# A change to a kernel

A Trainium2 kernel in raw Bass for eight cores. Each change is traced through the code before it is run; then its result is given, and at the end why.

## The reference

~~~python
import jax, jax.numpy as jnp
from jax import lax
import numpy as np
D_MODEL = 1024
BATCH = 32
SEQ = 2048
DEPTH = 2
HEAD_DIM = 64
N_Q_HEADS = 16
N_KV_HEADS = 4
GQA_GROUP = N_Q_HEADS // N_KV_HEADS
ATTN_WIDTH = N_Q_HEADS * HEAD_DIM
KV_WIDTH = N_KV_HEADS * HEAD_DIM
WINDOW = 128
BLOCK = WINDOW
CONV_WIDTH = D_MODEL
CONV_K = 3
D_FF = 4 * D_MODEL
RMS_EPS = 1e-6
NEG_INF = -1e30
IN_SPLIT_SIZES = (ATTN_WIDTH, KV_WIDTH, KV_WIDTH, CONV_WIDTH, CONV_WIDTH, CONV_WIDTH, D_MODEL, D_MODEL)
IN_COLS = sum(IN_SPLIT_SIZES)
kernel_name = "hybrid_swa_sink_alibi_shortconv_gated_block"
def rmsnorm(x, g):
    xf = x.astype(jnp.float32)
    y = xf * lax.rsqrt(jnp.mean(xf * xf, axis=-1, keepdims=True) + RMS_EPS)
    return (y * g.astype(jnp.float32)).astype(x.dtype)
def alibi_slopes():
    h = np.arange(1, N_Q_HEADS + 1, dtype=np.float32)
    return jnp.asarray(np.power(np.float32(2.0), -8.0 * h / N_Q_HEADS), dtype=jnp.float32)
def sliding_window_sink_attention(q, k, v, sinks):
    B, S = q.shape[0], q.shape[1]
    nblk = S // BLOCK
    qb = q.reshape(B, nblk, BLOCK, N_KV_HEADS, GQA_GROUP, HEAD_DIM)
    kb = k.reshape(B, nblk, BLOCK, N_KV_HEADS, HEAD_DIM)
    vb = v.reshape(B, nblk, BLOCK, N_KV_HEADS, HEAD_DIM)
    pad = ((0, 0), (1, 0), (0, 0), (0, 0), (0, 0))
    k_band = jnp.concatenate([jnp.pad(kb[:, :-1], pad), kb], axis=2)
    v_band = jnp.concatenate([jnp.pad(vb[:, :-1], pad), vb], axis=2)
    qb = jnp.moveaxis(qb, 1, 0)
    k_band = jnp.moveaxis(k_band, 1, 0)
    v_band = jnp.moveaxis(v_band, 1, 0)
    r = jnp.arange(BLOCK)[:, None]
    j = jnp.arange(2 * BLOCK)[None, :]
    dist = BLOCK + r - j
    in_window = (dist >= 0) & (dist < WINDOW)
    slopes = alibi_slopes().reshape(N_KV_HEADS, GQA_GROUP)
    bias = -slopes[:, :, None, None] * dist.astype(jnp.float32)[None, None]
    sink = sinks.astype(jnp.float32).reshape(1, N_KV_HEADS, GQA_GROUP, 1, 1)
    scale = HEAD_DIM ** -0.5
    def one_block(args):
        qi, ki, vi, i = args
        s = jnp.einsum('bqhgd,bkhd->bhgqk', qi, ki, preferred_element_type=jnp.float32) * scale + bias
        valid = in_window & ((i - 1) * BLOCK + j >= 0)
        s = jnp.where(valid, s, NEG_INF)
        m = jnp.maximum(jnp.max(s, axis=-1, keepdims=True), sink)
        p = jnp.exp(s - m)
        denom = jnp.sum(p, axis=-1, keepdims=True) + jnp.exp(sink - m)
        return jnp.einsum('bhgqk,bkhd->bqhgd', (p / denom).astype(vi.dtype), vi)
    out = lax.map(one_block, (qb, k_band, v_band, jnp.arange(nblk)))
    return jnp.moveaxis(out, 0, 1).reshape(B, S, ATTN_WIDTH)
def gated_short_conv(b_gate, c_gate, u, conv_w, conv_b):
    y = c_gate * u
    z = lax.conv_general_dilated(
        y, conv_w[:, None, :], window_strides=(1,), padding=[(CONV_K - 1, 0)],
        dimension_numbers=('NWC', 'WIO', 'NWC'), feature_group_count=CONV_WIDTH)
    return b_gate * (z + conv_b)
def setup_inputs(seed: int = 0) -> dict:
    key = jax.random.key(seed)
    ks = jax.random.split(key, 18)
    f32 = jnp.float32
    nrm = lambda k, shape, s: jax.random.normal(k, shape, f32) * s
    return {
        "x": nrm(ks[0], (BATCH, SEQ, D_MODEL), 1.0),
        "g_mix": 1.0 + nrm(ks[1], (DEPTH, D_MODEL), 0.02),
        "w_in": nrm(ks[2], (DEPTH, D_MODEL, IN_COLS), D_MODEL ** -0.5),
        "b_gates": nrm(ks[3], (DEPTH, 2 * D_MODEL), 0.02),
        "sinks": nrm(ks[4], (DEPTH, N_Q_HEADS), 1.0),
        "w_attn_out": nrm(ks[5], (DEPTH, ATTN_WIDTH, D_MODEL), ATTN_WIDTH ** -0.5),
        "conv_w": nrm(ks[6], (DEPTH, CONV_K, CONV_WIDTH), CONV_K ** -0.5),
        "conv_b": nrm(ks[7], (DEPTH, CONV_WIDTH), 0.02),
        "w_conv_out": nrm(ks[8], (DEPTH, CONV_WIDTH, D_MODEL), CONV_WIDTH ** -0.5),
        "w_o": nrm(ks[9], (DEPTH, D_MODEL, D_MODEL), D_MODEL ** -0.5),
        "g_mlp": 1.0 + nrm(ks[10], (DEPTH, D_MODEL), 0.02),
        "w_up": nrm(ks[11], (DEPTH, D_MODEL, D_FF), D_MODEL ** -0.5),
        "w_down": nrm(ks[12], (DEPTH, D_FF, D_MODEL), D_FF ** -0.5),
        "g_final": 1.0 + nrm(ks[13], (D_MODEL,), 0.02),
    }
def reference(x, g_mix, w_in, b_gates, sinks, w_attn_out, conv_w, conv_b, w_conv_out, w_o,
              g_mlp, w_up, w_down, g_final):
    B, S, _ = x.shape
    split_idx = list(np.cumsum(IN_SPLIT_SIZES)[:-1])
    for l in range(DEPTH):
        h = rmsnorm(x, g_mix[l])
        proj = jnp.einsum('bsd,dc->bsc', h, w_in[l])
        q, k, v, cb, cc, cu, ga, gc = jnp.split(proj, split_idx, axis=-1)
        q = q.reshape(B, S, N_Q_HEADS, HEAD_DIM)
        k = k.reshape(B, S, N_KV_HEADS, HEAD_DIM)
        v = v.reshape(B, S, N_KV_HEADS, HEAD_DIM)
        y_attn = jnp.einsum('bse,ed->bsd', sliding_window_sink_attention(q, k, v, sinks[l]), w_attn_out[l])
        y_conv = jnp.einsum('bse,ed->bsd', gated_short_conv(cb, cc, cu, conv_w[l], conv_b[l]), w_conv_out[l])
        gate_a = jax.nn.sigmoid(ga + b_gates[l, :D_MODEL])
        gate_c = jax.nn.sigmoid(gc + b_gates[l, D_MODEL:])
        merged = gate_a * y_attn + gate_c * y_conv
        x = x + jnp.einsum('bsd,de->bse', merged, w_o[l])
        h2 = rmsnorm(x, g_mlp[l])
        u = jnp.square(jax.nn.relu(jnp.einsum('bsd,df->bsf', h2, w_up[l])))
        x = x + jnp.einsum('bsf,fd->bsd', u, w_down[l])
    return rmsnorm(x, g_final)
~~~

## The kernel

This version passes the check below.

~~~python
import numpy as np
import ml_dtypes
import concourse.bass as bass
import concourse.mybir as mybir
from concourse.bass_utils import run_bass_kernel_spmd
F32 = mybir.dt.float32
BF16 = mybir.dt.bfloat16
AF = mybir.ActivationFunctionType
ALU = mybir.AluOpType
D = 1024
KC = 8
T = 512
NBLK = 4
L_FULL = 2
SEQ = 2048
N_CORES = 8
NQH = 16
HD = 64
EPS = 1e-6
NWSLOT = 5
NPSB = 8
SPASS = (1, 2, 0, 1, 2)
XP = 4
WP = 4
TDMA = 3
OQ, OK_, OV, OCB, OCC, OCU, OGA, OGC = 0, 1024, 1280, 1536, 2560, 3584, 4608, 5632
HE = [0, 1, 2, 3, 8, 9, 10, 11]
HO = [4, 5, 6, 7, 12, 13, 14, 15]
def _win_perm():
    cols = []
    for c in range(8):
        cols += list(range(OQ + HE[c] * 64, OQ + HE[c] * 64 + 64))
        cols += list(range(OQ + HO[c] * 64, OQ + HO[c] * 64 + 64))
    cols += list(range(OK_, OK_ + 256))
    cols += list(range(OV, OV + 256))
    for i in range(8):
        cols += list(range(OCC + 128 * i, OCC + 128 * i + 128))
        cols += list(range(OCU + 128 * i, OCU + 128 * i + 128))
        cols += list(range(OCB + 128 * i, OCB + 128 * i + 128))
        cols += list(range(OGC + 128 * i, OGC + 128 * i + 128))
    cols += list(range(OGA, OGA + 1024))
    return np.asarray(cols, dtype=np.int64)
MQ, MKV, MC, MGA = 0, 1024, 1536, 5632
def _tile_catalogue():
    t = [("win", 0, MQ, 512), ("win", 0, MQ + 512, 512), ("win", 0, MKV, 512)]
    t += [("win", 0, MC + 512 * i, 512) for i in range(8)]
    t += [("wco", 0, 512 * jg, 512) for jg in range(2)]
    for jg in range(2):
        t += [("win", 0, MGA + 512 * jg, 512), ("wao", 0, 512 * jg, 512)]
    t += [("wo", 0, 512 * og, 512) for og in range(2)]
    t += [("wup", 0, 512 * fg, 512) for fg in range(8)]
    t += [("wdn", 1024 * kq, 512 * og, 512) for og in range(2) for kq in range(4)]
    return t
T512 = _tile_catalogue()
TIDX = {k: i for i, k in enumerate(T512)}
class Prog:
    ENG = ["pe", "act", "dve", "pool", "sp"]
    def __init__(self):
        self.q = {e: [] for e in self.ENG}
        self.cnt = {}
        self.seen = {e: {} for e in self.ENG}
        self.lastw = {}
        self.readers = {}
    def op(self, eng, fn, reads=(), writes=(), inc=True, dma=None):
        deps = {}
        def add(t):
            if t is None:
                return
            s, v = t
            if v > deps.get(s, 0):
                deps[s] = v
        for r in reads:
            add(self.lastw.get(r))
        for w in writes:
            add(self.lastw.get(w))
            rd = self.readers.get(w)
            if rd:
                for s, v in rd.items():
                    add((s, v))
        waits = []
        seen = self.seen[eng]
        for s, v in deps.items():
            if s == "pe" and eng == "pe":
                continue
            if v > seen.get(s, 0):
                waits.append((s, v))
                seen[s] = v
        if dma is not None:
            self.cnt[dma] = self.cnt.get(dma, 0) + 16
            tok = (dma, self.cnt[dma])
            incspec = (dma, 16)
        elif inc:
            self.cnt[eng] = self.cnt.get(eng, 0) + 1
            tok = (eng, self.cnt[eng])
            incspec = (eng, 1)
        else:
            tok = (eng, self.cnt.get(eng, 0) + 1)
            incspec = None
        self.q[eng].append((waits, fn, incspec))
        for r in reads:
            rd = self.readers.setdefault(r, {})
            if tok[1] > rd.get(tok[0], 0):
                rd[tok[0]] = tok[1]
        for w in writes:
            self.lastw[w] = tok
            self.readers[w] = {}
        return tok
    def final_wait(self, eng, toks):
        waits = []
        for s, v in toks:
            if v > self.seen[eng].get(s, 0):
                waits.append((s, v))
                self.seen[eng][s] = v
        self.q[eng].append((waits, None, None))
    def sem_keys(self):
        return list(self.cnt.keys())
def build_program(ntiles, depth, tiles_per_seq=4, dbg=None):
    nc = bass.Bass("TRN2", target_bir_lowering=False)
    L = depth
    dt = nc.dram_tensor
    N512 = len(T512)
    x_d = dt("x", [ntiles, 128, KC * T], F32, kind="ExternalInput").ap()
    out_d = dt("out", [ntiles, 128, KC * T], F32, kind="ExternalOutput").ap()
    w512_d = dt("w512", [L, N512, 128, KC * 512], F32, kind="ExternalInput").ap()
    NPV = L * 64 + 8
    pvec_d = dt("pvec", [128, NPV], F32, kind="ExternalInput").ap()
    sink_d = dt("sinkb", [128, L * 16], F32, kind="ExternalInput").ap()
    etab_d = dt("etab", [128, 2 * 16 * 128], F32, kind="ExternalInput").ap()
    idb_d = dt("identb", [128, 128], BF16, kind="ExternalInput").ap()
    scr512 = dt("wscr512", [L, N512, 128, KC * 512], BF16, kind="Internal").ap()
    sb = nc.alloc_sbuf_tensor
    big = sb("big", [128, 32, T], BF16)
    xT = sb("xT", [128, 2, KC, T], F32)
    hb = sb("hb", [128, KC, T], BF16)
    mbuf = sb("mbuf", [128, KC, T], F32)
    kT = sb("kT", [128, L, 2, 5 * 128], BF16)
    Vt = sb("Vt", [128, L, 5, 4 * 65], BF16)
    etab = sb("etab_s", [128, 2, 16, 128], F32)
    PT = sb("PT", [128, 4, 1024], BF16)
    sexp = sb("sexp", [128, 4, T], F32)
    ccs = sb("ccs", [128, T], F32)
    yb = sb("yb", [128, 2, T + 2], F32)
    zb = sb("zb", [128, 2, T], F32)
    yh = sb("yh", [128, L, 8, 2], F32)
    attn_n = sb("attn_n", [128, 3, D], BF16)
    den = sb("den", [128, 2, 8], F32)
    rden = sb("rden", [128, 2, 8], F32)
    wk = sb("wk", [128, 5, T], F32)
    ssb = sb("ssb", [128, T], BF16)
    mse = sb("mse", [128, T], F32)
    rst = sb("rst", [128, 3, T], F32)
    wbuf = sb("wbuf", [128, NWSLOT, KC, 512], BF16)
    pvec = sb("pvec_s", [128, NPV], F32)
    hbias = sb("hbias", [128, L, 16], F32)
    sexpk = sb("sinkexp", [128, L * 16], F32)
    epsc = sb("epsc", [128, 1], F32)
    identb = sb("identb_s", [128, 128], BF16)
    ones = sb("ones", [128, 128], BF16)
    psf = nc.alloc_psum_tensor("psf", [128, NPSB, 512], F32)
    P = Prog()
    P.sbuf_left = nc.sbuf_bytes_remaining
    def col(name, l, c):
        base = {"g_mix": 0, "g_mlp": 8, "b_ga": 16, "b_gc": 24, "cw0": 32, "cw1": 40, "cw2": 48, "cb": 56}[name]
        o = l * 64 + base + c
        return pvec[:, o:o + 1]
    def gfin(c):
        o = L * 64 + c
        return pvec[:, o:o + 1]
    PV_, SK_, ET_, ID_, ON_, EP_, HBI_ = [("c", i) for i in range(7)]
    def emit_xload(t, pieces=XP, after=()):
        b = t % 2
        n = KC // pieces
        for p in range(pieces):
            P.op("sp", lambda e, t=t, b=b, p=p, n=n: e.dma_start(
                out=xT[:, b, p * n:(p + 1) * n, :].rearrange("q a n -> q (a n)"),
                in_=x_d[t, :, p * n * T:(p + 1) * n * T]),
                reads=after, writes=[("xT", b, p * n + i) for i in range(n)], dma=("xl", b, p))
    P.op("sp", lambda e: e.dma_start(out=pvec[:], in_=pvec_d), writes=[PV_], dma=("cst", 0))
    emit_xload(0, KC)
    X0 = [("xT", 0, KC - 1)]
    P.op("sp", lambda e: e.dma_start(out=sexpk[:], in_=sink_d), reads=X0, writes=[SK_], dma=("cst", 1))
    P.op("sp", lambda e: e.dma_start(out=identb[:], in_=idb_d), reads=X0, writes=[ID_], dma=("cst", 2))
    P.op("sp", lambda e: e.dma_start(out=etab[:].rearrange("p a h q -> p (a h q)"), in_=etab_d), reads=X0, writes=[ET_], dma=("cst", 3))
    P.q["sp"][-1][0].append((("w", 1), 16))
    P.op("dve", lambda e: e.memset(ones[:], 1.0), writes=[ON_])
    P.op("dve", lambda e: e.memset(epsc[:], EPS), writes=[EP_])
    P.op("dve", lambda e: e.memset(Vt[:], 1.0), writes=[("V", l, s) for l in range(L) for s in range(5)])
    for l in range(L):
        P.op("dve", lambda e, l=l: e.tensor_scalar(hbias[:, l, :], pvec[:, l * 64 + 16:l * 64 + 32], 0.5, None, ALU.mult),
             reads=[PV_], writes=[HBI_])
    wtiles = []
    sp_at = []
    cur = {"t": 0}
    def wget(kind, l, r0, c0, ncol):
        i = len(wtiles)
        slot = i % NWSLOT
        res = ("w", slot)
        rd = dict(P.readers.get(res, {}))
        wtiles.append(((kind, l, r0, c0, ncol), slot, rd, cur["t"]))
        fill = i // NWSLOT + 1
        P.lastw[res] = (res, 16 * fill)
        P.readers[res] = {}
        P.cnt[res] = 16 * fill
        if i == 0:
            for p in range(WP - 1):
                P.lastw[("wf", p)] = (("wf", p), 16)
                P.cnt[("wf", p)] = 16
        sp_at.append(len(P.q["sp"]))
        return slot
    def emit_weight_dmas():
        seen = P.seen["pool"]
        q = P.q["pool"]
        st_cnt = {}
        stored = {}
        stores = []
        def need(s, v, waits):
            if v > seen.get(s, 0):
                waits.append((s, v))
                seen[s] = v
        nth = {}
        for i, ((kind, l, r0, c0, ncol), slot, rd, t_) in enumerate(wtiles):
            idx = TIDX[(kind, r0, c0, ncol)]
            scr = scr512[l, idx]
            srcf = w512_d[l, idx]
            key = (l, idx)
            if key not in nth:
                nth[key] = len(nth)
            fill = i // NWSLOT + 1
            waits = []
            for s, v in rd.items():
                need(s, v, waits)
            if i in (1, 2):
                need(("xl", 0, KC // 2 * i - 1), 16, waits)
            if st_cnt.get(slot, 0):
                need(("ws", slot), st_cnt[slot], waits)
            dst = wbuf[:, slot, :, 0:ncol]
            if key in stored:
                need(stored[key][0], stored[key][1], waits)
                s_ = scr.rearrange("p (kc n) -> p kc n", kc=KC)
            else:
                s_ = srcf.rearrange("p (kc n) -> p kc n", kc=KC)
            np_ = WP if i == 0 else 1
            n_ = KC // np_
            for p in range(np_):
                q.append((waits if p == 0 else [], (lambda e, dst=dst, s_=s_, p=p, n_=n_: e.dma_start(
                    out=dst[:, p * n_:(p + 1) * n_, :], in_=s_[:, p * n_:(p + 1) * n_, :])),
                    (("w", slot) if p == np_ - 1 else ("wf", p), 16)))
            if key not in stored and t_ == (1 if nth[key] < 10 else SPASS[nth[key] % len(SPASS)]):
                st_cnt[slot] = st_cnt.get(slot, 0) + 16
                P.cnt[("ws", slot)] = st_cnt[slot]
                stored[key] = (("ws", slot), st_cnt[slot])
                d_ = scr.rearrange("p (kc n) -> p kc n", kc=KC)
                stores.append((sp_at[max(i - 1, 0)], ([(("w", slot), 16 * fill)], (lambda e, dst=dst, d_=d_: e.dma_start(
                    out=d_, in_=dst)), (("ws", slot), 16))))
        for at, item in reversed(stores):
            P.q["sp"].insert(at, item)
    psstate = {"n": 0, "ring": list(range(NPSB))}
    def psget():
        r = psstate["ring"]
        b = r[psstate["n"] % len(r)]
        psstate["n"] += 1
        return b
    rr = {}
    def ring(name, n):
        v = rr.get(name, 0)
        rr[name] = v + 1
        return v % n
    def mm(b, lhsT, rhs, start, stop, reads, inc):
        P.op("pe", lambda e: e.matmul(psf[:, b, :], lhsT, rhs, start=start, stop=stop),
             reads=reads, writes=[("ps", b)], inc=inc)
    def mm_group(b, slot, c0, src):
        for kc in range(KC):
            ap, res = src(kc)
            mm(b, wbuf[:, slot, kc, c0:c0 + 128], ap, kc == 0, kc == KC - 1, [("w", slot), res], kc == KC - 1)
    def mm_outer(bs, slot, src):
        for kc in range(KC):
            ap, res = src(kc)
            p = kc * WP // KC
            wres = ("wf", p) if len(wtiles) == 1 and p < WP - 1 else ("w", slot)
            for c, b in enumerate(bs):
                mm(b, wbuf[:, slot, kc, c * 128:(c + 1) * 128], ap, kc == 0, kc == KC - 1,
                   [wres, res], kc == KC - 1)
    def bigc(i):
        return big[:, i, :]
    H0, Q0, CV0, AT0 = 0, 8, 16, 24
    def s_hb(kc):
        return hb[:, kc, :], ("hb", kc)
    def s_h0(kc):
        return bigc(H0 + kc), ("big", H0 + kc)
    def s_cv(kc):
        return bigc(CV0 + kc), ("big", CV0 + kc)
    def s_at(kc):
        return bigc(AT0 + kc), ("big", AT0 + kc)
    def stat_chunk(xb, kc):
        acc = sexp[:, 0, :]
        if kc == 0:
            P.op("act", lambda e: e.activation(acc, xT[:, xb, kc, :], AF.Square),
                 reads=[("xT", xb, kc)], writes=[("sx", 0)])
            return
        s = 1 + ring("sq", 3)
        P.op("act", lambda e: e.activation(sexp[:, s, :], xT[:, xb, kc, :], AF.Square),
             reads=[("xT", xb, kc)], writes=[("sx", s)])
        if kc == KC - 1:
            P.op("dve", lambda e: e.tensor_tensor(ssb[:], acc, sexp[:, s, :], ALU.add),
                 reads=[("sx", 0), ("sx", s)], writes=[("ssb",)])
        else:
            P.op("dve", lambda e: e.tensor_tensor(acc, acc, sexp[:, s, :], ALU.add),
                 reads=[("sx", 0), ("sx", s)], writes=[("sx", 0)])
    def stat_mm():
        b = psget()
        mm(b, ones[:], ssb[:], True, True, [ON_, ("ssb",)], True)
        return b
    def stat_fin(b, r, power):
        P.op("act", lambda e: e.activation(mse[:], psf[:, b, :], AF.Ln, bias=epsc[:, 0:1], scale=1.0 / D),
             reads=[("ps", b), EP_], writes=[("mse",)])
        P.op("act", lambda e: e.activation(rst[:, r, :], mse[:], AF.Exp, scale=power),
             reads=[("mse",)], writes=[("rst", r)])
    R1, R2, RF = 0, 1, 2
    def norm_chunk(dst, dres, xb, kc, g, r):
        P.op("dve", lambda e: e.scalar_tensor_tensor(dst, xT[:, xb, kc, :], g, rst[:, r, :], ALU.mult, ALU.mult),
             reads=[("xT", xb, kc), ("rst", r), PV_], writes=[dres])
    def h_ahead(xb, kc):
        norm_chunk(hb[:, kc, :], ("hb", kc), xb, kc, col("g_mix", 0, kc), R1)
    def emit_final(t, pieces):
        xb = t % 2
        for kc in range(KC):
            norm_chunk(xT[:, xb, kc, :], ("xT", xb, kc), xb, kc, gfin(kc), RF)
            if (kc + 1) % (KC // pieces) == 0:
                n = KC // pieces
                k0 = kc + 1 - n
                P.op("sp", lambda e, k0=k0, n=n: e.dma_start(
                    out=out_d[t, :, k0 * T:(k0 + n) * T],
                    in_=xT[:, xb, k0:k0 + n, :].rearrange("q a n -> q (a n)")),
                    reads=[("xT", xb, k0 + i) for i in range(n)], dma=("xo", xb, kc))
    fin = []
    for kc in range(KC):
        P.op("dve", lambda e, kc=kc: e.tensor_scalar(hb[:, kc, :], xT[:, 0, kc, :], col("g_mix", 0, kc), None, ALU.mult),
             reads=[("xT", 0, kc), PV_], writes=[("hb", kc)])
        stat_chunk(0, kc)
    def emit_layer(t, l):
        xb = t % 2
        first = (t % tiles_per_seq == 0)
        last_of_seq = (t % tiles_per_seq == tiles_per_seq - 1)
        late = l > 0 or t == 0
        s_h = s_h0 if late else s_hb
        psstate["ring"] = list(range(NPSB))
        def q_evict(b, c):
            if not late:
                P.op("act", lambda e: e.activation(bigc(Q0 + c), psf[:, b, :], AF.Copy, scale=0.125),
                     reads=[("ps", b)], writes=[("big", Q0 + c)])
            else:
                P.op("dve", lambda e: e.scalar_tensor_tensor(bigc(Q0 + c), psf[:, b, :], 0.125, rst[:, R1, :], ALU.mult, ALU.mult),
                     reads=[("ps", b), ("rst", R1)], writes=[("big", Q0 + c)])
        def h_mix(kc):
            norm_chunk(bigc(H0 + kc), ("big", H0 + kc), xb, kc, col("g_mix", l, kc), R1)
        slot = wget("win", l, 0, MQ, 512)
        bs = [psget() for _ in range(4)]
        mm_outer(bs, slot, s_hb)
        if late:
            stat_fin(stat_mm(), R1, -0.5)
            h_mix(0)
            h_mix(1)
        for c in range(4):
            q_evict(bs[c], c)
        if late:
            for kc in range(2, KC):
                h_mix(kc)
        slot = wget("win", l, 0, MQ + 512, 512)
        for c in range(4):
            b = psget()
            mm_group(b, slot, c * 128, s_hb)
            if fin and c == 0:
                stat_fin(stat_mm(), RF, -0.5)
            q_evict(b, 4 + c)
        slot = wget("win", l, 0, MKV, 512)
        for cc_ in range(2):
            b = psget()
            mm_group(b, slot, cc_ * 128, s_hb)
            if late:
                P.op("dve", lambda e, b=b, cc_=cc_: e.tensor_tensor(kT[:, l, cc_, 128:640], psf[:, b, :], rst[:, R1, :], ALU.mult),
                     reads=[("ps", b), ("rst", R1)], writes=[("kT", l, 1 + s_) for s_ in range(4)])
            else:
                P.op("act", lambda e, b=b, cc_=cc_: e.activation(kT[:, l, cc_, 128:640], psf[:, b, :], AF.Copy),
                     reads=[("ps", b)], writes=[("kT", l, 1 + s_) for s_ in range(4)])
        for blk in range(NBLK):
            b = psget()
            for kc in range(KC):
                ap, res = s_h(kc)
                P.op("pe", lambda e, b=b, slot=slot, kc=kc, blk=blk, ap=ap: e.matmul(
                    psf[:, b, 0:256], ap[:, blk * 128:(blk + 1) * 128], wbuf[:, slot, kc, 256:512],
                    start=(kc == 0), stop=(kc == KC - 1)),
                    reads=[("w", slot), res], writes=[("ps", b)], inc=(kc == KC - 1))
            P.op("act", lambda e, b=b, blk=blk: e.activation(
                Vt[:, l, 1 + blk, :].rearrange("p (g d) -> p g d", g=4)[:, :, 0:64],
                psf[:, b, 0:256].rearrange("p (g d) -> p g d", g=4), AF.Copy),
                reads=[("ps", b)], writes=[("V", l, 1 + blk)])
        if fin:
            emit_final(fin.pop(0), XP)
        if t == 0 and l == 0:
            P.op("act", lambda e: e.activation(sexpk[:], sexpk[:], AF.Exp), reads=[SK_], writes=[SK_])
        emit_mix(t, l, s_h, first, last_of_seq)
        psstate["ring"] = list(range(NPSB))
        gq = []
        def ga(j, sg):
            bg = psget()
            mm_group(bg, sg, (j % 4) * 128, s_h)
            gs = ring("gate", 3)
            P.op("act", lambda e: e.activation(wk[:, gs, :], psf[:, bg, :], AF.Tanh, bias=hbias[:, l, j:j + 1], scale=0.5),
                 reads=[("ps", bg), HBI_], writes=[("wk", gs)])
            gq.append(gs)
        def ya(j, sw):
            by = psget()
            mm_group(by, sw, (j % 4) * 128, s_at)
            gs = gq.pop(0)
            ts = 3 + ring("tmpb", 2)
            P.op("dve", lambda e: e.scalar_tensor_tensor(wk[:, ts, :], wk[:, gs, :], 1.0, psf[:, by, :], ALU.add, ALU.mult),
                 reads=[("ps", by), ("wk", gs)], writes=[("wk", ts)])
            P.op("dve", lambda e: e.tensor_tensor(bigc(CV0 + j), wk[:, ts, :], mbuf[:, j, :], ALU.add),
                 reads=[("wk", ts), ("m", j)], writes=[("big", CV0 + j)])
        sgs, sws = {}, {}
        seq = [("g", 0), ("g", 1), ("g", 2)]
        for j in range(8):
            seq.append(("y", j))
            if j + 3 < 8:
                seq.append(("g", j + 3))
        for kind, j in seq:
            if kind == "g":
                if j // 4 not in sgs:
                    sgs[j // 4] = wget("win", l, 0, MGA + 512 * (j // 4), 512)
                ga(j, sgs[j // 4])
            else:
                if j // 4 not in sws:
                    sws[j // 4] = wget("wao", l, 0, 512 * (j // 4), 512)
                ya(j, sws[j // 4])
        def wo_evict(b, j):
            P.op("dve", lambda e: e.scalar_tensor_tensor(xT[:, xb, j, :], psf[:, b, :], 0.5, xT[:, xb, j, :], ALU.mult, ALU.add),
                 reads=[("ps", b), ("xT", xb, j)], writes=[("xT", xb, j)])
            P.op("act", lambda e: e.activation(hb[:, j, :], xT[:, xb, j, :], AF.Copy, scale=col("g_mlp", l, j)),
                 reads=[("xT", xb, j), PV_], writes=[("hb", j)])
        slot = wget("wo", l, 0, 0, 512)
        bs = [psget() for _ in range(4)]
        mm_outer(bs, slot, s_cv)
        for j in range(4):
            wo_evict(bs[j], j)
        slot = wget("wo", l, 0, 512, 512)
        for j in range(4, 8):
            b = psget()
            mm_group(b, slot, (j - 4) * 128, s_cv)
            wo_evict(b, j)
            stat_chunk(xb, j - 4)
        def up_evict(b, f):
            rs = ring("relu", 3)
            P.op("act", lambda e: e.activation(wk[:, rs, :], psf[:, b, :], AF.Relu),
                 reads=[("ps", b)], writes=[("wk", rs)])
            P.op("dve", lambda e: e.tensor_tensor(bigc(f), wk[:, rs, :], wk[:, rs, :], ALU.mult),
                 reads=[("wk", rs)], writes=[("big", f)])
        for fg in range(8):
            slot = wget("wup", l, 0, 512 * fg, 512)
            if fg == 0:
                bs = [psget() for _ in range(4)]
                mm_outer(bs, slot, s_hb)
                for ff in range(4):
                    up_evict(bs[ff], ff)
                continue
            for ff in range(4):
                b = psget()
                mm_group(b, slot, ff * 128, s_hb)
                up_evict(b, 4 * fg + ff)
                if fg == 1:
                    stat_chunk(xb, 4 + ff)
            if fg == 2:
                stat_fin(stat_mm(), R2, -1.0)
        ahead = l == L - 1 and t + 1 < ntiles
        if ahead:
            nxb = (t + 1) % 2
        for og in range(2):
            bs = [psget() for _ in range(4)]
            for kq in range(4):
                slot = wget("wdn", l, 1024 * kq, 512 * og, 512)
                for jj in range(4):
                    for kc in range(KC):
                        f = kq * 8 + kc
                        mm(bs[jj], wbuf[:, slot, kc, jj * 128:(jj + 1) * 128], bigc(f), f == 0, f == 31,
                           [("w", slot), ("big", f)], kc == KC - 1)
                if og == 0 and ahead:
                    if kq == 0:
                        for kc in range(KC):
                            stat_chunk(nxb, kc)
                    if kq == 1:
                        stat_fin(stat_mm(), R1, -0.5)
            if og == 0 and ahead:
                for kc in range(KC):
                    h_ahead(nxb, kc)
            for jj in range(4):
                j = 4 * og + jj
                ts = 3 + ring("tmpb", 2)
                P.op("dve", lambda e, b=bs[jj], ts=ts: e.tensor_tensor(wk[:, ts, :], psf[:, b, :], rst[:, R2, :], ALU.mult),
                     reads=[("ps", bs[jj]), ("rst", R2)], writes=[("wk", ts)])
                P.op("dve", lambda e, ts=ts, j=j: e.tensor_tensor(xT[:, xb, j, :], wk[:, ts, :], xT[:, xb, j, :], ALU.add),
                     reads=[("wk", ts), ("xT", xb, j)], writes=[("xT", xb, j)])
                if l + 1 < L:
                    P.op("act", lambda e, j=j: e.activation(hb[:, j, :], xT[:, xb, j, :], AF.Copy, scale=col("g_mix", l + 1, j)),
                         reads=[("xT", xb, j), PV_], writes=[("hb", j)])
            for j in range(4 * og, 4 * og + 4):
                stat_chunk(xb, j)
    def emit_mix(t, l, s_h, first, last_of_seq):
        psstate["ring"] = [4, 5, 6, 7]
        fill = []
        cv = {"prev": None}
        def emit_cb():
            slot_, i_, s_ = cv["prev"]
            bcb = psget()
            mm_group(bcb, slot_, 256, s_h)
            P.op("dve", lambda e: e.tensor_tensor(bigc(CV0 + i_), psf[:, bcb, :], zb[:, s_, :], ALU.mult),
                 reads=[("ps", bcb), ("z", s_)], writes=[("big", CV0 + i_)])
        cslot = {}
        def conv_c(i):
            cslot[i] = wget("win", l, 0, MC + 512 * i, 512)
            bcc = psget()
            mm_group(bcc, cslot[i], 0, s_h)
            P.op("act", lambda e: e.activation(ccs[:], psf[:, bcc, :], AF.Copy),
                 reads=[("ps", bcc)], writes=[("ccs",)])
        def conv_u(i):
            bcu = psget()
            mm_group(bcu, cslot[i], 128, s_h)
            s = ring("conv", 2)
            if first:
                P.op("dve", lambda e: e.memset(yb[:, s, 0:2], 0.0), writes=[("ybh", s)])
            else:
                P.op("dve", lambda e: e.tensor_copy(yb[:, s, 0:2], yh[:, l, i, :]),
                     reads=[("yh", l, i)], writes=[("ybh", s)])
            P.op("dve", lambda e: e.tensor_tensor(yb[:, s, 2:T + 2], psf[:, bcu, :], ccs[:], ALU.mult),
                 reads=[("ps", bcu), ("ccs",)], writes=[("yb", s)])
            P.op("act", lambda e: e.activation(zb[:, s, :], yb[:, s, 2:T + 2], AF.Identity, bias=col("cb", l, i), scale=col("cw2", l, i)),
                 reads=[("yb", s), PV_], writes=[("z", s)])
            P.op("dve", lambda e: e.scalar_tensor_tensor(zb[:, s, :], yb[:, s, 1:T + 1], col("cw1", l, i), zb[:, s, :], ALU.mult, ALU.add),
                 reads=[("yb", s), ("ybh", s), ("z", s)], writes=[("z", s)])
            P.op("dve", lambda e: e.scalar_tensor_tensor(zb[:, s, :], yb[:, s, 0:T], col("cw0", l, i), zb[:, s, :], ALU.mult, ALU.add),
                 reads=[("yb", s), ("ybh", s), ("z", s)], writes=[("z", s)])
            if not last_of_seq:
                P.op("dve", lambda e: e.tensor_copy(yh[:, l, i, :], yb[:, s, T:T + 2]),
                     reads=[("yb", s)], writes=[("yh", l, i)])
            cv["prev"] = (cslot[i], i, s)
        def gc(j):
            bg = psget()
            mm_group(bg, cslot[j], 384, s_h)
            P.op("act", lambda e: e.activation(mbuf[:, j, :], psf[:, bg, :], AF.Tanh, bias=hbias[:, l, 8 + j:9 + j], scale=0.5),
                 reads=[("ps", bg), HBI_], writes=[("m", j)])
        sws = {}
        def yc(j):
            if j // 4 not in sws:
                sws[j // 4] = wget("wco", l, 0, 512 * (j // 4), 512)
            by = psget()
            mm_group(by, sws[j // 4], (j % 4) * 128, s_cv)
            P.op("dve", lambda e: e.scalar_tensor_tensor(mbuf[:, j, :], mbuf[:, j, :], 1.0, psf[:, by, :], ALU.add, ALU.mult),
                 reads=[("ps", by), ("m", j)], writes=[("m", j)])
        for i in range(8):
            fill.append(lambda i=i: conv_c(i))
            if i > 0:
                fill.append(emit_cb)
            fill.append(lambda i=i: conv_u(i))
            if i < 6:
                fill.append(lambda i=i: gc(i))
        fill.append(emit_cb)
        fill.append(lambda: gc(6))
        fill.append(lambda: gc(7))
        for j in range(8):
            fill.append(lambda j=j: yc(j))
        def F(n):
            for _ in range(n):
                if fill:
                    fill.pop(0)()
        def emit_scores(blk, gp, st):
            kbs = [1] if (first and blk == 0) else [0, 1]
            for kb in kbs:
                slot_k = blk + kb
                for p in range(2):
                    b = 2 * kb + p
                    P.op("pe", lambda e, p=p, b=b, slot_k=slot_k: e.matmul(
                        psf[:, b, :].rearrange("p (a q) -> p a q", a=4),
                        kT[p * 64:(p + 1) * 64, l, gp, slot_k * 128:(slot_k + 1) * 128],
                        big[p * 64:(p + 1) * 64, Q0 + 4 * gp:Q0 + 4 * gp + 4, blk * 128:(blk + 1) * 128],
                        start=True, stop=True),
                        reads=[("kT", l, slot_k)] + [("big", Q0 + 4 * gp + a) for a in range(4)],
                        writes=[("ps", b)], inc=True)
            for kb in kbs:
                sx = [("sx", 2 * kb), ("sx", 2 * kb + 1)]
                P.op("act", lambda e, kb=kb: e.activation(sexp[:, 2 * kb:2 * kb + 2, :], psf[:, 2 * kb:2 * kb + 2, :], AF.Exp),
                     reads=[("ps", 2 * kb), ("ps", 2 * kb + 1)], writes=sx)
                P.op("dve", lambda e, kb=kb: e.tensor_tensor(
                    PT[:, 2 * st + kb, :],
                    sexp[:, 2 * kb:2 * kb + 2, :].rearrange("p a n -> p (a n)"),
                    etab[:, kb, 8 * gp:8 * gp + 8, :].rearrange("p a n -> p (a n)"), ALU.mult),
                    reads=sx + [ET_], writes=[("PT", 2 * st + kb)])
            return blk, gp, st, kbs
        by_dma = t >= TDMA
        ablk = [ring("an", 3) for _ in range(NBLK)]
        def emit_pv(unit):
            blk, gp, st, kbs = unit
            an = ablk[blk]
            for p in range(2):
                g = 2 * gp + p
                for a in range(4):
                    for ki, kb in enumerate(kbs):
                        P.op("pe", lambda e, a=a, kb=kb, ki=ki, p=p, g=g: e.matmul(
                            psf[:, p, a * 65:(a + 1) * 65], PT[:, 2 * st + kb, p * 512 + a * 128:p * 512 + (a + 1) * 128],
                            Vt[:, l, blk + kb, g * 65:(g + 1) * 65], start=(ki == 0), stop=(ki == len(kbs) - 1)),
                            reads=[("PT", 2 * st + kb), ("V", l, blk + kb)], writes=[("ps", p)],
                            inc=(a == 3 and ki == len(kbs) - 1))
            ds = ring("den", 2)
            pv = psf[:, 0:2, 0:260].rearrange("p b (a d) -> p b a d", a=4)
            bk = [("ps", 0), ("ps", 1)]
            P.op("dve", lambda e: e.tensor_tensor(
                den[:, ds, :].rearrange("p (b a) -> p b a", b=2), pv[:, :, :, 64],
                sexpk[:, l * 16 + 8 * gp:l * 16 + 8 * gp + 8].rearrange("p (b a) -> p b a", b=2), ALU.add),
                reads=bk + [SK_], writes=[("den", ds)])
            P.op("dve", lambda e: e.reciprocal(rden[:, ds, :], den[:, ds, :]),
                 reads=[("den", ds)], writes=[("rden", ds)])
            P.op("dve", lambda e: e.tensor_tensor(
                attn_n[:, an, gp * 512:(gp + 1) * 512].rearrange("p (b a d) -> p b a d", b=2, a=4),
                pv[:, :, :, 0:64],
                rden[:, ds, :].rearrange("p (b a) -> p b a", b=2).unsqueeze(3).broadcast_to([128, 2, 4, 64]), ALU.mult),
                reads=bk + [("rden", ds)], writes=[("attn_n", an, 2 * gp), ("attn_n", an, 2 * gp + 1)])
        def emit_tr(blk):
            an = ablk[blk]
            if by_dma:
                P.op("sp", lambda e: e.dma_start_transpose(
                    out=big[:, AT0:AT0 + 8, blk * 128:(blk + 1) * 128], in_=attn_n[:, an, :]),
                    reads=[("attn_n", an, g) for g in range(4)], writes=[("big", AT0 + j) for j in range(8)], dma=("tr", blk))
                return
            b = 2
            pst = psf[:, b, :].bitcast(BF16)
            for j in range(8):
                P.op("pe", lambda e, j=j: e.transpose(pst[:, j * 128:(j + 1) * 128], attn_n[:, an, j * 128:(j + 1) * 128], identb[:]),
                     reads=[("attn_n", an, j // 2), ID_], writes=[("ps", b)], inc=(j == 7))
            P.op("act", lambda e: e.activation(
                big[:, AT0:AT0 + 8, blk * 128:(blk + 1) * 128], pst.rearrange("p (a q) -> p a q", a=8), AF.Copy),
                reads=[("ps", b)], writes=[("big", AT0 + j) for j in range(8)])
        units = [(blk, gp) for blk in range(NBLK) for gp in range(2)]
        pend = None
        tr = []
        for n, (blk, gp) in enumerate(units):
            u = emit_scores(blk, gp, n % 2)
            F(1 if by_dma and n > 3 else 2)
            if tr:
                emit_tr(tr.pop(0))
            if pend is not None:
                emit_pv(pend)
                if pend[1] == 1 and by_dma:
                    emit_tr(pend[0])
                elif pend[1] == 1:
                    tr.append(pend[0])
            F(3 if by_dma or n < 7 else 1)
            pend = u
        emit_pv(pend)
        if by_dma:
            emit_tr(pend[0])
        while fill:
            F(1)
        if not by_dma:
            emit_tr(pend[0])
        if not last_of_seq:
            P.op("dve", lambda e: e.tensor_copy(kT[:, l, :, 0:128], kT[:, l, :, 512:640]),
                 reads=[("kT", l, 4)], writes=[("kT", l, 0)])
            P.op("dve", lambda e: e.tensor_copy(Vt[:, l, 0, :], Vt[:, l, 4, :]),
                 reads=[("V", l, 4)], writes=[("V", l, 0)])
    for t in range(ntiles):
        cur["t"] = t
        for l in range(L):
            emit_layer(t, l)
            if l == 0 and t + 1 < ntiles:
                emit_xload(t + 1, after=[("big", H0)] if t == 0 else ())
        fin.append(t)
    psstate["ring"] = list(range(NPSB))
    stat_fin(stat_mm(), RF, -0.5)
    emit_final(fin.pop(0), KC)
    emit_weight_dmas()
    P.final_wait("sp", [(k, v) for k, v in P.cnt.items() if isinstance(k, tuple) and k[0] == "xo"])
    sems = {}
    for k in P.sem_keys():
        nm = "s_" + ("_".join(str(z) for z in k) if isinstance(k, tuple) else str(k))
        sems[k] = nc.alloc_semaphore(nm)
    def runner(name):
        def body(e):
            for waits, fn, inc in P.q[name]:
                for s, v in waits:
                    e.wait_ge(sems[s], v)
                if fn is None:
                    continue
                ins = fn(e)
                if inc is not None:
                    ins.then_inc(sems[inc[0]], inc[1])
        return body
    with nc.Block() as block:
        block.tensor(runner("pe"))
        block.scalar(runner("act"))
        block.vector(runner("dve"))
        block.gpsimd(runner("pool"))
        block.sync(runner("sp"))
    return nc, P
def host_consts(depth):
    slopes = np.power(np.float32(2.0), -8.0 * np.arange(1, NQH + 1, dtype=np.float32) / NQH).astype(np.float32)
    j = np.arange(128)[:, None]
    r = np.arange(128)[None, :]
    et = np.zeros((128, 2, NQH, 128), dtype=np.float32)
    for h in range(NQH):
        dprev = (128 + r - j).astype(np.float32)
        dcur = (r - j).astype(np.float32)
        et[:, 0, h, :] = np.where(j > r, np.exp(-slopes[h] * np.maximum(dprev, 0.0)), 0.0)
        et[:, 1, h, :] = np.where(j <= r, np.exp(-slopes[h] * np.maximum(dcur, 0.0)), 0.0)
    identb = np.eye(128, dtype=np.float32).astype(ml_dtypes.bfloat16)
    return et.reshape(128, -1), identb
def prep_weights(inputs, depth):
    L = depth
    perm = _win_perm()
    ws = {
        "win": np.asarray(inputs["w_in"], dtype=np.float32)[:L][:, :, perm],
        "wao": np.asarray(inputs["w_attn_out"], dtype=np.float32),
        "wco": np.asarray(inputs["w_conv_out"], dtype=np.float32),
        "wo": np.asarray(inputs["w_o"], dtype=np.float32),
        "wup": np.asarray(inputs["w_up"], dtype=np.float32),
        "wdn": np.asarray(inputs["w_down"], dtype=np.float32),
    }
    def tiled(tiles):
        out = np.empty((L, len(tiles), 128, KC * tiles[0][3]), dtype=np.float32)
        for l in range(L):
            for i, (kind, r0, c0, n) in enumerate(tiles):
                blk = ws[kind][l, r0:r0 + 1024, c0:c0 + n]
                out[l, i] = blk.reshape(KC, 128, n).transpose(1, 0, 2).reshape(128, KC * n)
        return out
    def cols(v):
        return np.asarray(v, dtype=np.float32).reshape(8, 128).T
    pv = np.zeros((128, L * 64 + 8), dtype=np.float32)
    for l in range(L):
        o = l * 64
        pv[:, o + 0:o + 8] = cols(inputs["g_mix"][l])
        pv[:, o + 8:o + 16] = cols(inputs["g_mlp"][l])
        pv[:, o + 16:o + 24] = cols(np.asarray(inputs["b_gates"])[l, :D])
        pv[:, o + 24:o + 32] = cols(np.asarray(inputs["b_gates"])[l, D:])
        pv[:, o + 32:o + 40] = cols(np.asarray(inputs["conv_w"])[l, 0])
        pv[:, o + 40:o + 48] = cols(np.asarray(inputs["conv_w"])[l, 1])
        pv[:, o + 48:o + 56] = cols(np.asarray(inputs["conv_w"])[l, 2])
        pv[:, o + 56:o + 64] = cols(inputs["conv_b"][l])
    pv[:, L * 64:L * 64 + 8] = cols(inputs["g_final"])
    sinkb = np.ascontiguousarray(np.broadcast_to(np.asarray(inputs["sinks"], dtype=np.float32)[:L].reshape(1, L * 16), (128, L * 16)))
    et, identb = host_consts(L)
    shared = {
        "w512": tiled(T512),
        "pvec": pv, "sinkb": sinkb, "etab": et, "identb": identb,
    }
    return shared
_CACHE = {}
def run(inputs, depth=L_FULL, seq=SEQ, dbg=None):
    x = np.asarray(inputs["x"], dtype=np.float32)
    B, S, _ = x.shape
    assert S == seq and B % N_CORES == 0
    bpc = B // N_CORES
    tiles_per_seq = S // T
    ntiles = bpc * tiles_per_seq
    key = (ntiles, depth, tiles_per_seq, dbg)
    if key not in _CACHE:
        _CACHE[key] = build_program(ntiles, depth, tiles_per_seq, dbg)[0]
    nc = _CACHE[key]
    shared = prep_weights(inputs, depth)
    in_maps = []
    for c in range(N_CORES):
        m = dict(shared)
        xc = x[c * bpc:(c + 1) * bpc].reshape(ntiles, T, KC, 128)
        m["x"] = np.ascontiguousarray(xc.transpose(0, 3, 2, 1)).reshape(ntiles, 128, KC * T)
        in_maps.append(m)
    res = run_bass_kernel_spmd(nc, in_maps, core_ids=list(range(N_CORES)))
    outs = [np.asarray(r["out"], dtype=np.float32).reshape(ntiles, 128, KC, T).transpose(0, 3, 2, 1).reshape(bpc, S, D)
            for r in res.results]
    return np.concatenate(outs, axis=0)
def kernel(**inputs):
    return run(inputs)
~~~

## The check

Each version is built for the chip and then run in the instruction-level simulator with its race detector on. The run must end, and the outputs must be finite and agree with the reference within bounds. A version can fail by a data race, a semaphore race, a deadlock, NaN or inf, wrong values, a read of memory that it has not written, or a refusal by the build. The simulator fills memory that was never written with NaN and refuses most reads of bytes that still belong to an earlier tile.

## Change 1, to the kernel above

~~~diff
--- before.py
+++ after.py
@@ -19,9 +19,10 @@
 EPS = 1e-6
 NWSLOT = 5
 NPSB = 8
-SPASS = (1, 2, 0, 1, 2)
+SPASS = (1, 2, 3, 2, 0, 3, 2, 1, 3, 2)
 XP = 4
 WP = 4
+FPOOL = 3
 TDMA = 3
 OQ, OK_, OV, OCB, OCC, OCU, OGA, OGC = 0, 1024, 1280, 1536, 2560, 3584, 4608, 5632
 HE = [0, 1, 2, 3, 8, 9, 10, 11]
@@ -125,7 +126,7 @@
     NPV = L * 64 + 8
     pvec_d = dt("pvec", [128, NPV], F32, kind="ExternalInput").ap()
     sink_d = dt("sinkb", [128, L * 16], F32, kind="ExternalInput").ap()
-    etab_d = dt("etab", [128, 2 * 16 * 128], F32, kind="ExternalInput").ap()
+    dist_d = dt("dist", [128, 2 * 128], F32, kind="ExternalInput").ap()
     idb_d = dt("identb", [128, 128], BF16, kind="ExternalInput").ap()
     scr512 = dt("wscr512", [L, N512, 128, KC * 512], BF16, kind="Internal").ap()
     sb = nc.alloc_sbuf_tensor
@@ -180,8 +181,7 @@
     X0 = [("xT", 0, KC - 1)]
     P.op("sp", lambda e: e.dma_start(out=sexpk[:], in_=sink_d), reads=X0, writes=[SK_], dma=("cst", 1))
     P.op("sp", lambda e: e.dma_start(out=identb[:], in_=idb_d), reads=X0, writes=[ID_], dma=("cst", 2))
-    P.op("sp", lambda e: e.dma_start(out=etab[:].rearrange("p a h q -> p (a h q)"), in_=etab_d), reads=X0, writes=[ET_], dma=("cst", 3))
-    P.q["sp"][-1][0].append((("w", 1), 16))
+    P.op("sp", lambda e: e.dma_start(out=ccs[:, 0:256], in_=dist_d), reads=X0, writes=[("ccs",)], dma=("cst", 3))
     P.op("dve", lambda e: e.memset(ones[:], 1.0), writes=[ON_])
     P.op("dve", lambda e: e.memset(epsc[:], EPS), writes=[EP_])
     P.op("dve", lambda e: e.memset(Vt[:], 1.0), writes=[("V", l, s) for l in range(L) for s in range(5)])
@@ -208,8 +208,8 @@
         sp_at.append(len(P.q["sp"]))
         return slot
     def emit_weight_dmas():
-        seen = P.seen["pool"]
-        q = P.q["pool"]
+        seen = {}
+        q = []
         st_cnt = {}
         stored = {}
         stores = []
@@ -254,6 +254,7 @@
                     out=d_, in_=dst)), (("ws", slot), 16))))
         for at, item in reversed(stores):
             P.q["sp"].insert(at, item)
+        P.q["pool"][:0] = q
     psstate = {"n": 0, "ring": list(range(NPSB))}
     def psget():
         r = psstate["ring"]
@@ -324,7 +325,11 @@
     def emit_final(t, pieces):
         xb = t % 2
         for kc in range(KC):
-            norm_chunk(xT[:, xb, kc, :], ("xT", xb, kc), xb, kc, gfin(kc), RF)
+            if t + 1 == ntiles and kc < FPOOL:
+                P.op("pool", lambda e, kc=kc: e.tensor_tensor(xT[:, xb, kc, :], xT[:, xb, kc, :], rst[:, RF, :], ALU.mult),
+                     reads=[("xT", xb, kc), ("rst", RF)], writes=[("xT", xb, kc)])
+            else:
+                norm_chunk(xT[:, xb, kc, :], ("xT", xb, kc), xb, kc, gfin(kc), RF)
             if (kc + 1) % (KC // pieces) == 0:
                 n = KC // pieces
                 k0 = kc + 1 - n
@@ -360,6 +365,11 @@
             stat_fin(stat_mm(), R1, -0.5)
             h_mix(0)
             h_mix(1)
+        if t == 0 and l == 0:
+            for h in range(NQH):
+                P.op("act", lambda e, h=h: e.activation(etab[:, :, h, :], ccs[:, 0:256].rearrange("p (b r) -> p b r", b=2), AF.Exp,
+                                                        scale=-(2.0 ** (-8.0 * (h + 1) / NQH))),
+                     reads=[("ccs",)], writes=[ET_])
         for c in range(4):
             q_evict(bs[c], c)
         if late:
@@ -501,8 +511,14 @@
                 if l + 1 < L:
                     P.op("act", lambda e, j=j: e.activation(hb[:, j, :], xT[:, xb, j, :], AF.Copy, scale=col("g_mix", l + 1, j)),
                          reads=[("xT", xb, j), PV_], writes=[("hb", j)])
-            for j in range(4 * og, 4 * og + 4):
-                stat_chunk(xb, j)
+                if l + 1 == L:
+                    stat_chunk(xb, j)
+                    if t + 1 == ntiles and j < FPOOL:
+                        P.op("act", lambda e, j=j: e.activation(xT[:, xb, j, :], xT[:, xb, j, :], AF.Copy, scale=gfin(j)),
+                             reads=[("xT", xb, j), PV_], writes=[("xT", xb, j)])
+            if l + 1 < L:
+                for j in range(4 * og, 4 * og + 4):
+                    stat_chunk(xb, j)
     def emit_mix(t, l, s_h, first, last_of_seq):
         psstate["ring"] = [4, 5, 6, 7]
         fill = []
@@ -640,8 +656,9 @@
         pend = None
         tr = []
         for n, (blk, gp) in enumerate(units):
+            F(1 if n == 0 else 0)
             u = emit_scores(blk, gp, n % 2)
-            F(1 if by_dma and n > 3 else 2)
+            F(1 if n == 0 or by_dma and n > 3 else 2)
             if tr:
                 emit_tr(tr.pop(0))
             if pend is not None:
@@ -650,7 +667,7 @@
                     emit_tr(pend[0])
                 elif pend[1] == 1:
                     tr.append(pend[0])
-            F(3 if by_dma or n < 7 else 1)
+            F((4 if n == 6 else 3) if by_dma else 3 if n < 7 else 1)
             pend = u
         emit_pv(pend)
         if by_dma:
@@ -699,17 +716,11 @@
         block.sync(runner("sp"))
     return nc, P
 def host_consts(depth):
-    slopes = np.power(np.float32(2.0), -8.0 * np.arange(1, NQH + 1, dtype=np.float32) / NQH).astype(np.float32)
     j = np.arange(128)[:, None]
     r = np.arange(128)[None, :]
-    et = np.zeros((128, 2, NQH, 128), dtype=np.float32)
-    for h in range(NQH):
-        dprev = (128 + r - j).astype(np.float32)
-        dcur = (r - j).astype(np.float32)
-        et[:, 0, h, :] = np.where(j > r, np.exp(-slopes[h] * np.maximum(dprev, 0.0)), 0.0)
-        et[:, 1, h, :] = np.where(j <= r, np.exp(-slopes[h] * np.maximum(dcur, 0.0)), 0.0)
+    d = np.concatenate([np.where(j > r, 128 + r - j, 30000), np.where(j <= r, r - j, 30000)], axis=1).astype(np.float32)
     identb = np.eye(128, dtype=np.float32).astype(ml_dtypes.bfloat16)
-    return et.reshape(128, -1), identb
+    return d, identb
 def prep_weights(inputs, depth):
     L = depth
     perm = _win_perm()
@@ -743,10 +754,10 @@
         pv[:, o + 56:o + 64] = cols(inputs["conv_b"][l])
     pv[:, L * 64:L * 64 + 8] = cols(inputs["g_final"])
     sinkb = np.ascontiguousarray(np.broadcast_to(np.asarray(inputs["sinks"], dtype=np.float32)[:L].reshape(1, L * 16), (128, L * 16)))
-    et, identb = host_consts(L)
+    d, identb = host_consts(L)
     shared = {
         "w512": tiled(T512),
-        "pvec": pv, "sinkb": sinkb, "etab": et, "identb": identb,
+        "pvec": pv, "sinkb": sinkb, "dist": d, "identb": identb,
     }
     return shared
 _CACHE = {}
~~~

### Trace

1. Hunks in order.
- `SPASS` grows to ten entries with values 0 to 3. It picks the pass `t_` at which a weight tile is stored to `wscr512`. `FPOOL = 3` is new.
- `etab_d` [128, 4096] becomes `dist_d` [128, 256].
- The etab load and its appended wait on `("w", 1)` go. A load of `dist` into `ccs[:, 0:256]` takes over the semaphore `("cst", 3)`.
- `emit_weight_dmas` builds a local `q` with a local `seen`, then prepends it to the pool queue.
- `emit_final` moves chunks 0 to 2 of the last tile to a pool `tensor_tensor`.
- Sixteen ACT Exp instructions write `etab` at t=0, l=0.
- The last down-projection interleaves `stat_chunk` per j, with an in-place ACT scale by `gfin(j)` on the last tile.
- `emit_mix` moves some filler calls.
- Host: `host_consts` returns distances; the input is renamed.

2. Who writes `etab`, and is its source ready? The DMA runs with `writes=[("ccs",)]`, so `lastw[("ccs",)] = (("cst",3),16)`. The first Exp reads `("ccs",)` and waits for 16. The DMA itself waits on `X0`, the eighth x piece, on SP's own list, and nothing there depends on ACT, so no cycle forms. Only columns 0 to 255 are read, and all are written: [128, 256] on both sides. The view `"p (b r) -> p b r", b=2` is [128,2,128], and `etab[:, :, h, :]` is [128,2,128].

3. Who reads and overwrites after that? All sixteen write `ET_`; each waits on its predecessor's act count, since `op` skips only pe-on-pe. The DVE multiply lists `ET_` in its reads and waits for the last. `conv_c(0)` writes `("ccs",)`: `add((s, v))` over the readers covers the sixteenth Exp. Those Exps are emitted before `emit_mix`, so no filler overwrites `ccs` early, the new `F(1)` before the first scores included.

4. Values. Old slope for head h is 2^(-8(h+1)/16); the new scale is its negative. Previous block: j>r gives 128+r-j, from 1 to 127; current block: r-j, 0 to 127. Masked entries are 30000. The smallest slope, h=15, is 2^-8, so the argument is -117.2 and the exact exponential about 1e-51, below every fp32 subnormal; h=0 gives about -21213. The result is 0, as before, not NaN. The ScalarE page of the Trainium skill describes a saturation range for far inputs, so the large argument is not a special case. Exp error of a few hundred ULP is about 2e-5, small beside the bf16 `PT`.

5. Does anything rely on the removed SP wait on `("w", 1)`? It only delayed the etab DMA and what stands behind it on SP. No other list entry takes its order from it. Inserted stores carry their own `[(("w", slot), 16 * fill)]`.

6. Pool queue. Before, `P.seen["pool"]` was empty when the weights were emitted. Now the three pool multiplies have filled it, and the weight loads start from a local `seen = {}`. Prepending puts all weight DMAs ahead of the multiplies. Can a weight DMA need a multiply? Its waits are PE readers, `ws`, `xl` and stored keys; none is the pool count. The multiplies come last, so no cycle.

7. Stores at pass 3 while transposes run on SP (`by_dma = t >= TDMA`). Suspicion: store i sits at `sp_at[i-1]`, waits for load i, which waits for the PE readers of tile i-5; if such a reader sits behind a transpose queued after the store, SP deadlocks. A layer has 35 tiles, and 35 mod 5 = 0.
DMA-pass fills consumed: 5,5,5,5,4,4,5,4 = 37 of 40. Filler indices: conv_c(0) 0, conv_c(1) 3, then every 4 to conv_c(6) at 23, conv_c(7) 26, gc(6) 30, gc(7) 31, yc(0) 32, yc(4) 36. So tile 10 is fetched in unit 5, tile 11 in unit 6, tile 12 in unit 7.
Store 11 waits for load 11, hence for tile 6 (conv 3), last used by `emit_cb` in i=4, long before. Store 12 needs tile 7, also done. In the gap between wget(i-1) and wget(i), tile i-5 is never read: a conv tile's last use is the next i's `emit_cb`, and gc(6), gc(7) read tiles 9 and 10 before wget 11.

8. The other PE dependence on a transpose is through `attn_n`, a ring of 3. Block 3 reuses block 0's slot, so the DVE of unit (3,0), emitted at n=7, waits for `emit_tr(0)`, emitted at n=2. A blocking store in front of that transpose would have to need PE work after n=7, but tiles are fetched every unit or so. `ya` reads AT0 only after all four transposes, and the stores of tiles 14 to 16 sit behind them. No cycle.

9. Could a store race with a refill, or a scratch read with its store? The refill has `need(("ws", slot), st_cnt[slot], waits)`, and a stored key carries `stored[key]`. Successive stores on one `ws` semaphore are separated by a refill that waited for the whole earlier count, so two in-flight DMAs never share it; the DMA page's warning about partial counts of 16 does not bite. Before the store, each pass reads `srcf`, always written. All 70 keys get a value between 0 and 3.

10. Per-j statistics, l = L-1. `ahead` statistics for the next tile finish during og 0, kq 0, and their sum is consumed by `stat_mm` in kq 1. Chunks 0 to 3 then start the accumulator afresh, chunks 4 to 7 follow in og 1; order and count match the old loop. For l=0 the loop after the jj loop is as before.

11. In-place scaling on the last tile: `stat_chunk(xb, j)` reads `xT` unscaled, then the Copy writes it with the Square's act token as a waited reader and the DVE add as last writer. Thus the mean square uses unscaled x. `gfin(j)` is a [128,1] fp32 column, the form already used by a Copy scale. No h of a following layer reads it.

12. Final multiply on pool: all operands are fp32 SBUF [128,512], none in PSUM, which the GPSIMD page forbids. It waits for ACT's Copy and for `("rst", RF)`. The product is x·g·rst, once each: chunks 0 to 2 skip `norm_chunk`. With `pieces` = 8, each output DMA reads its own chunk, and those of chunks 0 to 2 wait on the pool token. The key `"pool"` enters `cnt`, so a semaphore is allocated.

13. Filler before scores at n=0 draws from ring [4..7]; scores use 0 to 3, and transposes on PE bank 2. Every bank write waits for that bank's readers; its last writer is PE itself, for which `op` adds no wait. At n=6, yc(0) follows the last `emit_cb` in the list, so CV0 to CV7 have writers.

14. Weighing. No fault was followed to a failure. The riskiest new access is a pass-3 store on SP ahead of a transpose; it is closed by the capture of readers at `wget`, five tiles back. Second is the in-place `gfin` scale, closed by the reader tokens. The forecast is a pass.

Verdict before the run: it passes the check (chance of passing: 91 in 100).

### Result

The version passed the check. It also gave the right result on a Trainium2 chip.

## Why change 1 passed

A near version gave wrong values:

~~~text
output 0 (32, 2048, 1024): relative error 5.475e-01 (under 2e-2 is asked for); farthest at (22, 479, 925): 1.2664140462875366 for -2.5106918811798096
~~~

From that version to this one:

~~~diff
--- before.py
+++ after.py
@@ -364,4 +364,6 @@
         if late:
             stat_fin(stat_mm(), R1, -0.5)
+            h_mix(0)
+            h_mix(1)
         if t == 0 and l == 0:
             for h in range(NQH):
@@ -369,6 +371,4 @@
                                                         scale=-(2.0 ** (-8.0 * (h + 1) / NQH))),
                      reads=[("ccs",)], writes=[ET_])
-            h_mix(0)
-            h_mix(1)
         for c in range(4):
             q_evict(bs[c], c)
~~~

The delicate place is the start of `emit_layer`. The change opens `if t == 0 and l == 0:` for the sixteen `etab` Exps directly after `h_mix(0)` and `h_mix(1)`, which must stay under `if late:`, where `late = l > 0 or t == 0`. They write `("big", 0)` and `("big", 1)`; the later loop `for kc in range(2, KC)` covers only chunks 2 to 7.

The near version has the two calls inside the `t == 0 and l == 0` block. Then layer 1 of every tile never normalizes chunks 0 and 1. With `H0 = 0`, `s_h0` still reads `bigc(0)` and `bigc(1)`, which hold what `up_evict` wrote for f = 0 and 1 in layer 0: squared ReLU values, written and finite. V, the convolution inputs and both gates of layer 1 consume them; q and k read `hb` and are spared. That fits finite wrong values with relative error 5.475e-01 and no NaN.

Dependency tracking cannot notice it: the stale chunks have a recorded writer, so every wait is met. The rule comes from the code: each chunk that `s_h0` returns must be written in the same layer. This version also gave the right result on a chip.

The trace in hindsight. The forecast was right. Steps 7 and 8 decided it: store and transpose order on SP. Recounted, the 35 tiles, the 37 of 40 fillers and the indices 23, 26, 32 and 36 agree.

The trace never asked whether `h_mix(0)` and `h_mix(1)` kept their condition beside the inserted block, the point where the near version fails; steps 2 to 4 examined only that block's data. Step 8 closed its window with "tiles are fetched every unit or so", an estimate rather than a count. The passing run settles the doubts about the wide negative Exp arguments, the pass-3 stores and the pool multiplies.

To carry over. When a one-time block is inserted between statements guarded by a wider condition, check which guard each neighbouring statement ends under, and that a loop starting at 2 still has chunks 0 and 1 written on every pass that reads them.
